# A change to a kernel

A Trainium2 kernel in Tile. Each change is traced through the code before it is run; then its result is given, and at the end why.

## The inputs

From the reference program:

~~~python
D_MODEL = 1024
BATCH = 1
SEQ = 1024
DEPTH = 2
DEC_BATCH = 8
DEC_SEQ = 4
PAST_LEN = 8192
PAGE_SIZE = 128
N_EVEN = (DEPTH + 1) // 2
N_ODD = DEPTH // 2
A_WIDTH = D_MODEL // 2
A_GROUP = 16
A_GROUPS = A_WIDTH // A_GROUP
A_STATE = 64
S5_MIN_STEP = 1e-3
S5_MAX_STEP = 1e-1
B_WIDTH = D_MODEL // 2
B_EXPAND = 128
B_HEADS = B_WIDTH // B_EXPAND
B_KDIM = B_EXPAND
B_VDIM = B_WIDTH // B_HEADS
B_CHUNK = 16
EVEN_SPLITS = tuple(int(s) for s in np.cumsum([A_WIDTH, A_WIDTH, B_WIDTH, B_WIDTH, B_WIDTH]))
EVEN_IN = 2 * A_WIDTH + 4 * B_WIDTH
C_HEAD = 64
C_HEADS = D_MODEL // C_HEAD
C_DECAY_LORA = max(32, int(round(1.8 * D_MODEL ** 0.5 / 32)) * 32)
C_AAA_LORA = max(32, int(round(1.8 * D_MODEL ** 0.5 / 32)) * 32)
C_MV_LORA = max(32, int(round(1.3 * D_MODEL ** 0.5 / 32)) * 32)
C_GATE_LORA = max(32, int(round(0.6 * D_MODEL ** 0.8 / 32)) * 32)
C_VRES_LAYERS = max(N_ODD - 1, 0)
DECAY_SCALE = math.exp(-0.5)
RMS_EPS = 1e-6
GN_EPS = 64e-5
~~~

The reference program's inputs, by name, type and shape:

~~~text
x_prompt: float32 [1, 1024, 1024]
x_sample: float32 [8, 4, 1024]
state_ssm_re: float32 [1, 8, 32, 64]
state_ssm_im: float32 [1, 8, 32, 64]
state_hgrn: float32 [1, 8, 4, 128, 128]
state_wkv: float32 [1, 8, 16, 64, 64]
state_shift: float32 [1, 8, 1024]
norm_w: float32 [2, 1024]
final_norm_w: float32 [1024]
even_w_in: float32 [1, 1024, 3072]
even_w_out: float32 [1, 1024, 1024]
ssm_lambda_re: float32 [1, 32, 64]
ssm_lambda_im: float32 [1, 32, 64]
ssm_log_step: float32 [1, 32]
ssm_b_re: float32 [1, 32, 64, 16]
ssm_b_im: float32 [1, 32, 64, 16]
ssm_c_re: float32 [1, 32, 16, 64]
ssm_c_im: float32 [1, 32, 16, 64]
ssm_d: float32 [1, 32, 16]
ssm_glu_w: float32 [1, 512, 512]
ssm_glu_b: float32 [1, 512]
hgrn_lower_bounds: float32 [1, 512]
hgrn_norm_w: float32 [1, 128]
rw_mix: float32 [1, 6, 1024]
rw_w_rkvz: float32 [1, 4, 1024, 1024]
rw_w0: float32 [1, 1024]
rw_w1: float32 [1, 1024, 64]
rw_w2: float32 [1, 64, 1024]
rw_a0: float32 [1, 1024]
rw_a1: float32 [1, 1024, 64]
rw_a2: float32 [1, 64, 1024]
rw_v0: float32 [0, 1024]
rw_v1: float32 [0, 1024, 32]
rw_v2: float32 [0, 32, 1024]
rw_g1: float32 [1, 1024, 160]
rw_g2: float32 [1, 160, 1024]
rw_k_k: float32 [1, 1024]
rw_k_a: float32 [1, 1024]
rw_r_k: float32 [1, 16, 64]
rw_ln_w: float32 [1, 1024]
rw_ln_b: float32 [1, 1024]
rw_w_o: float32 [1, 1024, 1024]
~~~

## The kernel

This version passes the check below. Parts that the changes do not touch are left out, as marked.

~~~python
import math
from contextlib import ExitStack
from functools import partial
import concourse.bass as bass
import concourse.tile as tile
from concourse import mybir
from concourse.masks import make_identity
F32 = mybir.dt.float32
F32R = mybir.dt.float32r
U32 = mybir.dt.uint32
I32 = mybir.dt.int32
AF = mybir.ActivationFunctionType
ALU = mybir.AluOpType
PSUM = bass.MemoryType.PSUM
D = 1024
SEQ = 1024
NB, NS = 8, 4
NT = SEQ + NB * NS
KT = D // 128
CH = 352
NCH = 3
UN = 2
HALF = ((0, 512, ((0, 512),)), (512, 544, ((0, 272), (272, 272))))
# ... lines 24 to 28 left out
class Builder:
    def __init__(self, tc, I, O, dbg=None):
        self.tc, self.nc, self.I, self.O = tc, tc.nc, I, O
# ... lines 32 to 37 stand in the diff
        self.rate0 = (1.2, 1.2, 1.0)
        self.wcount, self.wpool = 0, 0
        self.nzr, self.nbk, self.nxh = 5, 4, 9
    def dump(self, name, src, idx=None):
        if name in self.dbg:
            dst = self.dbg[name]
            if idx is not None:
                dst = dst[idx]
            self.nc.sync.dma_start(dst, src)
    def dma(self, out, in_):
        self.nc.sync.dma_start(out, in_)
# ... lines 49 to 51 left out
    def evac(self, out, in_, cols, bias_to=None):
        ca, cd = 110 + 0.83 * cols, 80 + 1.04 * cols
        if bias_to == "act" or (bias_to is None and self.load["act"] + ca <= self.load["dve"] + cd):
            self.load["act"] += ca
            return self.nc.scalar.activation(out, in_, AF.Copy)
        self.load["dve"] += cd
        return self.nc.vector.tensor_copy(out, in_)
    def split(self, hi, lo, x, lo_pool=False):
        self.nc.scalar.activation(hi, x, AF.Copy)
        e = self.nc.gpsimd if lo_pool else self.nc.vector
        e.tensor_tensor(out=lo, in0=x, in1=hi.bitcast(F32), op=ALU.subtract)
    def constants(self):
# ... lines 64 to 66 left out
        self.ones = cp.tile([128, 128], F32, name="ones")
        nc.vector.memset(self.ones, 1.0)
        self.eps = cp.tile([128, 1], F32, name="eps")
# ... lines 70 to 77 left out
    def rstd_rows(self, ss, n):
        nc = self.nc
        nc.scalar.activation(ss, ss, AF.Sqrt, bias=self.eps[:n], scale=1.0 / D)
        nc.vector.reciprocal(out=ss, in_=ss)
# ... lines 82 to 85 left out
        ps = self.pq.tile([128, 128], F32, tag="xs", name="bc", bufs=3)
# ... lines 87 to 89 left out
        nc, I, V = self.nc, self.I, self.nc.vector
        c0, n, cuts = HALF[hf]
# ... lines 92 to 98 left out
            ss = xp.tile([128, 2], F32, tag="ss", name="ss", bufs=2)
# ... lines 100 to 108 left out
            ps = self.pq.tile([128, KT, 32], F32, tag="xs", name="tx", bufs=3)
# ... lines 110 to 113 left out
        xs = []
        for k in range(KT):
            x = self.xx.tile([128, 554], F32, tag="xn", name="x", bufs=8)
# ... lines 117 to 134 left out
        c0, n, cuts = HALF[hf]
        xs = []
        for k in range(KT):
            x = self.xx.tile([128, 554], F32, tag="xn", name="x", bufs=8)
# ... lines 139 to 141 left out
    def proj_in(self, hf, xs, order):
        nc = self.nc
        W = self.I["even_w_in"][0]
        c0, n, cuts = HALF[hf]
# ... lines 146 to 149 left out
            def out(ps, q0, q):
                if kind in (1, 2, 5):
                    self.load["act"] += 400
                    nc.scalar.activation(ev[:, q0:q0 + q], ps, AF.Silu)
                else:
                    self.evac(ev[:, q0:q0 + q], ps, q)
# ... lines 156 to 165 left out
        G = self.nc.gpsimd
# ... lines 167 to 177 left out
        nc, I = self.nc, self.I
        T = lambda name, *sh: sp.tile([128, *sh], F32, name=name)
# ... lines 180 to 188 left out
            ps = self.pq.tile([128, 32], F32, tag="xs", name="lps", bufs=3)
# ... lines 190 to 193 left out
        V, G = nc.vector, nc.gpsimd
        V.tensor_scalar(out=lr, in0=lr, scalar1=-1e-4, scalar2=None, op0=ALU.min)
        ls = T("ls", 32)
        self.dma(ls[:1], I["ssm_log_step"])
        ps = self.pq.tile([128, 32], F32, tag="xs", name="lps", bufs=3)
        nc.tensor.matmul(ps, self.ones[:1, :], ls[:1, :], start=True, stop=True)
        step, lrs, ang, rn, r = T("step", 32), T("lrs", 32), T("ang", 32), T("rn", 32), T("r", 32)
        en, er, ep, ek = T("en", 32), T("er", 32), T("ep", 32), sp.tile([128, 32], I32, name="ek")
# ... lines 202 to 222 left out
        V.tensor_tensor(out=lrs, in0=lr, in1=step, op=ALU.mult)
        V.tensor_tensor(out=ang, in0=li, in1=step, op=ALU.mult)
# ... lines 225 to 227 left out
        V.tensor_scalar(out=lrs, in0=lrs, scalar1=8.0, scalar2=None, op0=ALU.mult)
# ... lines 229 to 232 left out
        V.tensor_scalar(out=r, in0=r, scalar1=3.1415925, scalar2=-3.1415925, op0=ALU.min, op1=ALU.max)
        sn, hs, cs = T("sn", 32), T("hs", 32), T("cs", 32)
        nc.scalar.activation(sn, r, AF.Sin)
        nc.scalar.activation(hs, r, AF.Sin, scale=0.5)
        V.tensor_tensor(out=cs, in0=hs, in1=hs, op=ALU.mult)
        V.tensor_scalar(out=cs, in0=cs, scalar1=-2.0, scalar2=1.0, op0=ALU.mult, op1=ALU.add)
# ... lines 239 to 252 left out
        V.tensor_tensor(out=pr[:, :, 1], in0=mag, in1=cs, op=ALU.mult)
        V.tensor_tensor(out=pi[:, :, 1], in0=mag, in1=sn, op=ALU.mult)
# ... lines 255 to 261 left out
        V.tensor_tensor(out=den, in0=lr, in1=lr, op=ALU.mult)
        V.tensor_tensor(out=nr, in0=li, in1=li, op=ALU.mult)
        V.tensor_tensor(out=den, in0=den, in1=nr, op=ALU.add)
        V.reciprocal(out=den, in_=den)
        V.tensor_scalar(out=nr, in0=pr[:, :, 1], scalar1=1.0, scalar2=None, op0=ALU.subtract)
        nli = T("nli", 32)
        V.tensor_scalar(out=nli, in0=li, scalar1=-1.0, scalar2=None, op0=ALU.mult)
        cmul(V, cr, ci, (nr, pi[:, :, 1]), (lr, nli))
        V.tensor_tensor(out=cr, in0=cr, in1=den, op=ALU.mult)
        V.tensor_tensor(out=ci, in0=ci, in1=den, op=ALU.mult)
# ... lines 272 to 278 left out
        V.tensor_scalar(out=self.xi, in0=self.xi, scalar1=sgn, scalar2=-1.0, op0=ALU.mult, op1=ALU.mult)
        self.gr, self.gi = K("gr", 32, 9), K("gi", 32, 9)
        V.tensor_scalar(out=self.gr, in0=pr, scalar1=sgn, scalar2=None, op0=ALU.mult)
        V.tensor_scalar(out=self.gi, in0=pi, scalar1=-1.0, scalar2=None, op0=ALU.mult)
        self.a4r, self.a4i = K("a4r", 32), K("a4i", 32)
        V.tensor_copy(self.a4r, pr[:, :, 4])
        V.tensor_scalar(out=self.a4i, in0=pi[:, :, 4], scalar1=sgn, scalar2=-1.0, op0=ALU.mult, op1=ALU.mult)
        V.tensor_scalar(out=sn, in0=sn, scalar1=sgn, scalar2=None, op0=ALU.mult)
# ... lines 287 to 321 left out
                st = sp.tile([128, 128], F32, tag="st", name="st", bufs=2)
                for c, nm in ((0, x), (64, y)):
                    self.dma(st[:, c:c + 64], I[f"state_ssm_{nm}"][0, 4 * q:4 * q + 4].rearrange("b g p -> (b g) p"))
                ps = self.pq.tile([128, 128], F32, tag="xs", name="hps", bufs=3)
# ... lines 326 to 331 left out
        nc, I = self.nc, self.I
        V, G = nc.vector, nc.gpsimd
        g0 = 8 * m + 4 * e
        gs = slice(g0, g0 + 4)
        T = lambda name, *sh, bufs=1, dt=F32: sp.tile([128, *sh], dt, tag=name, name=name, bufs=bufs)
        PS = lambda *sh: self.pq.tile([128, *sh], F32, tag="xs", name="xs", bufs=3)
# ... lines 338 to 359 left out
        ps = PS(4, 128)
# ... lines 361 to 367 left out
        ps = PS(4, 128)
# ... lines 369 to 373 left out
        V.tensor_tensor(out=dd[:16], in0=self.ident[:16, :16].unsqueeze(1).broadcast_to([16, 4, 16]),
                        in1=self.dT[:16, gs].unsqueeze(2).broadcast_to([16, 4, 16]), op=ALU.mult)
        V.tensor_tensor(out=KK[:16, :, 0:16], in0=KK[:16, :, 0:16], in1=dd[:16], op=ALU.add)
# ... lines 377 to 405 left out
        G.tensor_tensor(out=r1, in0=r1, in1=r2, op=ALU.add)
        Ht = T("Ht", 4, 128)
        V.tensor_tensor_scan(out=f2(Ht), data0=f2(dec), data1=f2(r1), initial=0.0, op0=ALU.mult, op1=ALU.add)
        m1, m2, ms = T("r1", 4, 128), T("r2", 4, 128), T("tb", 4, 128)
        G.tensor_tensor(out=m2, in0=Ht, in1=sinn, op=ALU.mult)
        V.tensor_tensor(out=m1, in0=Ht, in1=cosn, op=ALU.mult)
# ... lines 412 to 416 left out
        V.tensor_tensor(out=HP[:, :, 1:128], in0=m1[:, :, 0:127], in1=ms[:, :, 0:127], op=ALU.add)
        V.tensor_tensor(out=self.fin[:, gs].unsqueeze(2), in0=m1[:, :, 127:128], in1=ms[:, :, 127:128], op=ALU.add)
        sf, sg = self.sfin[:, :, gs], T("sg", NB, 4)
        bc = lambda t: t[:, gs].unsqueeze(1).broadcast_to([128, NB, 4])
        V.tensor_tensor(out=sf, in0=self.h0[:, :, gs], in1=bc(self.a4r), op=ALU.mult)
        V.tensor_tensor(out=sg, in0=self.h0s[:, :, gs], in1=bc(self.a4i), op=ALU.mult)
        V.tensor_tensor(out=sf, in0=sf, in1=sg, op=ALU.add)
        V.tensor_tensor(out=sf, in0=sf, in1=sinc[:].rearrange("p g b -> p b g"), op=ALU.add)
# ... lines 425 to 438 left out
        ps = self.pq.tile([128, 128], F32, tag="xs", name="fps", bufs=3)
        nc.tensor.transpose(ps[:32], self.fin, self.ident)
        ft = sp.tile([128, 128], F32, tag="st", name="st", bufs=2)
# ... lines 442 to 445 left out
            ps = self.pq.tile([128, 128], F32, tag="xs", name="fps", bufs=3)
            nc.tensor.transpose(ps, self.sfin[:, 4 * q:4 * q + 4, :].rearrange("p b g -> p (b g)"), self.ident)
            ft = sp.tile([128, 128], F32, tag="st", name="st", bufs=2)
# ... lines 449 to 452 left out
        nc, G, V = self.nc, self.nc.gpsimd, self.nc.vector
        K = lambda name, *sh, dt=F32: kp.tile([128, *sh], dt, name=name)
        f = K("cauf", 128)
        G.affine_select(out=f, in_=self.ones, pattern=[[1, 128]], compare_op=ALU.is_ge, fill=0.0, base=0,
                        channel_multiplier=-1)
# ... lines 458 to 460 left out
        G.affine_select(out=self.bm[:32], in_=self.ones[:32, :NB], pattern=[[-NS, NB]], compare_op=ALU.is_ge, fill=0.0,
                        base=0, channel_multiplier=1)
# ... lines 463 to 481 left out
    def hgrn_head(self, sp, hf, h):
# ... lines 483 to 486 left out
        W = lambda name, bufs=1: T(name, 544, bufs=bufs)[:, :n]
# ... lines 488 to 652 left out
    def heads_out(self, hf, gp):
        c0, n, cuts = HALF[hf]
# ... lines 655 to 658 left out
    def proj_out(self, hf):
        nc, V = self.nc, self.nc.vector
        c0, n, cuts = HALF[hf]
        heads, glus = self.heads[hf], self.glus[hf]
        for m in range(KT):
# ... lines 664 to 671 left out
            parts = [([x[:, 4:8] for x in w], heads), ([x[:, 0:4] for x in w], glus)]
# ... lines 673 to 683 left out
    def PS(self, *sh, tag="t"):
        return self.pq.tile([128, *sh], F32, tag=tag, name=tag, bufs=self.banks[tag])
    def weights2(self, src, nk, m=128, name="w"):
        with self.tc.high_priority():
            wh = self.wp.tile([128, nk, m], F32R, tag="wh", name=f"{name}h", bufs=2)
            wl = self.wp.tile([128, nk, m], F32R, tag="wl", name=f"{name}l", bufs=2)
            for k in range(0, nk, 4):
                ws = self.wp.tile([128, 4, m], F32, tag="ws", name=f"{name}s", bufs=2)
                if isinstance(src, tuple):
                    for i, x in enumerate(src):
                        self.dma(ws[64 * i:64 * i + 64], x[:, 128 * k:128 * k + 512].rearrange("p (k m) -> p k m", m=m))
                else:
                    self.dma(ws, src.rearrange("(k p) m -> p k m", p=128)[:, k:k + 4])
                self.wcount += 1
                self.split(wh[:, k:k + 4], wl[:, k:k + 4], ws, lo_pool=self.wcount % 8 < self.wpool)
        return wh, wl
    def stage(self, tag, *sh, dt=F32):
        return self.prep.tile([128, *sh], dt, tag=tag, name=tag, bufs=2 if tag in ("ek", "es", "ea", "er") else 1)
    def bank(self):
        return self.dp.tile([128, 512], F32, tag="d", name="dps", bufs=self.banks["d"])
    def dense2(self, parts, cuts, out, m=128):
        terms = [(u, k, v) for (wh, wl), xs in parts for k, (a, b) in enumerate(xs) for u, v in ((wh, a), (wh, b), (wl, a))]
        for c0, n in cuts:
            p = self.bank()[:m, :n]
            for i, (u, k, v) in enumerate(terms):
                self.nc.tensor.matmul(p, u[:, k, :], v[:, c0:c0 + n], start=i == 0, stop=i == len(terms) - 1)
            with self.tc.high_priority():
                out(p, c0, n)
    def norm1(self, hf, temp):
        nc, V, G, A = self.nc, self.nc.vector, self.nc.gpsimd, self.nc.scalar
        c0, n, cuts = HALF[hf]
        T = lambda tag, *sh, bufs=1: self.ev.tile([128, *sh], F32, tag=tag, name=tag, bufs=bufs)
        acc, rs = temp(), temp()
        if hf:
            hs = T("mt", 288, bufs=2)[:, 0:256].rearrange("p (k t) -> p k t", t=32)
            self.xn = []
            for k in range(KT):
                self.dma(hs[:, k], self.h1_d[k][:, SEQ:NT])
                x = self.xx.tile([128, 554], F32, tag="xn", name="xn", bufs=8)
                self.dma(x[:, 1:513], self.h1_d[k][:, c0:c0 + 512])
                self.xn.append(x)
        for k, x in enumerate(self.xn):
            sq = temp()
            A.activation(sq[:, 0:512], x[:, 1:513], AF.Square)
            if hf:
                A.activation(sq[:, 512:544], hs[:, k], AF.Square)
# ... lines 730 to 784 left out
    def pair(self, n):
        return [self.xx.tile([128, 544], F32R, tag=t, name=t, bufs=self.nxh) for t in ("xh", "xl")]
    def cut(self, t, n, m=128):
        h, l = self.pair(n)
        self.split(h[:m, :n], l[:m, :n], t[:m, :n])
        return h, l
    def mixed(self, hf, m):
        V, A = self.nc.vector, self.nc.scalar
        c0, n, cuts = HALF[hf]
        xs = []
        with self.tc.high_priority():
            for k, x in enumerate(self.xn):
                j = m * KT + k
                c, o = self.mix[:, j:j + 1], self.omix[:, j:j + 1]
                xh, xl = self.pair(n)
                for p0 in (0, 256):
                    t, y = (self.ev.tile([128, 288], F32, tag=g, name=g, bufs=2) for g in ("mt", "mx"))
                    A.activation(t[:, 0:256], x[:, 1 + p0:257 + p0], AF.Copy, scale=o)
                    V.scalar_tensor_tensor(out=y[:, 0:256], in0=x[:, p0:p0 + 256], scalar=c, in1=t[:, 0:256],
                                           op0=ALU.mult, op1=ALU.add)
                    q = 256
                    if hf and p0:
                        smp = x[:, 513:553].rearrange("p (b t) -> p b t", t=NS + 1)
                        s3 = lambda t: t[:, 256:288].rearrange("p (b t) -> p b t", t=NS)
                        A.activation(s3(t), smp[:, :, 1:5], AF.Copy, scale=o)
                        V.scalar_tensor_tensor(out=s3(y), in0=smp[:, :, 0:4], scalar=c, in1=s3(t), op0=ALU.mult, op1=ALU.add)
                        q = 288
                    self.split(xh[:, p0:p0 + q], xl[:, p0:p0 + q], y[:, :q], lo_pool=True)
                xs.append((xh, xl))
        return xs
    def lora_weights(self, names):
        with self.tc.high_priority():
            T = lambda tag: self.wp.tile([128, KT, 128], F32R, tag=tag, name=tag, bufs=2)
            plain, scaled = (T("wh"), T("wl")), (T("wh"), T("wl"))
            for k in range(0, KT, 4):
                ws, wm = (self.wp.tile([128, 4, 128], F32, tag="ws", name="ws", bufs=2) for i in range(2))
                for i, (nm, m) in enumerate(names):
                    cs = slice(64 * i, 64 * i + 64)
                    self.dma(ws[:, :, cs], self.I[f"rw_{nm}1"][0].rearrange("(k p) m -> p k m", p=128)[:, k:k + 4])
                    j = m * KT + k
                    self.nc.gpsimd.tensor_tensor(out=wm[:, :, cs], in0=ws[:, :, cs], op=ALU.mult,
                                                 in1=self.mix[:, j:j + 4].unsqueeze(2).broadcast_to([128, 4, 64]))
                for (h, l), x in ((plain, ws), (scaled, wm)):
                    self.split(h[:, k:k + 4], l[:, k:k + 4], x)
        return plain, scaled
    def plain(self, hf):
        V, A, G = self.nc.vector, self.nc.scalar, self.nc.gpsimd
        c0, n, cuts = HALF[hf]
        xs = []
# ... lines 834 to 844 left out
    def difference(self, hf):
        V, A, G = self.nc.vector, self.nc.scalar, self.nc.gpsimd
        c0, n, cuts = HALF[hf]
        xs = []
# ... lines 849 to 863 left out
    def second(self, t):
        src = self.I["rw_g2"][0, :, 128 * t:128 * t + 128]
        T = lambda tag, dt: self.gp.tile([128, 2, 128], dt, tag=tag, name=tag, bufs=1 if dt == F32 else 2)
        with self.tc.high_priority():
            ws, wh, wl = T("w2s", F32), T("w2h", F32R), T("w2l", F32R)
# ... lines 869 to 875 left out
    def product(self, ps, w, x, c0, n, first, last):
        (wh, wl), (xh, xl) = w, x
        cs = slice(c0, c0 + n)
        self.nc.tensor.matmul(ps, wh, xh[:, cs], start=first, stop=False)
        self.nc.tensor.matmul(ps, wh, xl[:, cs], start=False, stop=False)
        self.nc.tensor.matmul(ps, wl, xh[:, cs], start=False, stop=last)
    def evt(self, name="ev"):
        return self.ev.tile([128, 544], F32, tag="ev", name=name, bufs=3)
    def l1_first(self, hf):
        nc, I, V, A = self.nc, self.I, self.nc.vector, self.nc.scalar
        c0, n, cuts = HALF[hf]
        cs = slice(c0, c0 + n)
        lo = self.evt("lora")
        parts = self.lora_weights((("w", 1), ("a", 4)))
        xs = self.plain(hf), self.difference(hf)
        def first(ps, q0, q):
            A.activation(lo[0:64, q0:q0 + q], ps[0:64], AF.Tanh)
            A.activation(lo[64:128, q0:q0 + q], ps[64:128], AF.Copy)
        self.dense2(list(zip(parts, xs)), cuts, first)
        yield
        wa = self.cut(lo, n)
        later = []
        for j, m, dst, name in ((0, 0, self.r_d, "r"), (1, 2, self.k_d, "k"), (2, 3, self.v_d, "v")):
            xs = self.mixed(hf, m)
            for t in range(KT):
                w = self.weights2(I["rw_w_rkvz"][0, j, :, 128 * t:128 * t + 128], KT)
                ev = self.evt()
                self.dense2([(w, xs)], cuts, lambda ps, q0, q: self.evac(ev[:, q0:q0 + q], ps, q))
                self.dma(dst[t][:, cs], ev[:, :n])
                if name in self.dbg:
                    self.dma(self.dbg[name][t][:, cs], ev[:, :n])
                if later:
                    later.pop(0)()
                if name == "k":
                    self.key_sums(hf, t, ev[:, :n])
# ... lines 911 to 913 left out
                if name == "v" and hf:
                    self.made["v"] += 1
                yield
            if name == "r":
                wh, wl = self.weights2((I["rw_w2"][0], I["rw_a2"][0]), KT)
                for m in range(KT):
                    for r0, bias, dst, name in ((0, self.w0, self.sw_d, "sw"), (64, self.a0, self.a_d, "aa")):
                        rs, ev = slice(r0, r0 + 64), self.evt()
                        for q0, q in cuts:
                            ps = self.bank()[:, :q]
                            self.product(ps, (wh[rs, m], wl[rs, m]), (wa[0][rs], wa[1][rs]), q0, q, True, True)
                            A.activation(ev[:, q0:q0 + q], ps, AF.Sigmoid, bias=bias[:, m:m + 1])
                        self.dma(dst[m][:, cs], ev[:, :n])
                        self.dump(name, ev[:, :n], (m, slice(0, 128), cs))
                    yield
    def rwkv_ready(self, hf, b):
        got = []
        def step(p):
            if got:
                self.rwkv_mask(hf, *got.pop())
            if p < 4:
                got.append(self.rwkv_pre(hf, 4 * b + p))
            else:
                self.rwkv_inverse(hf, b)
                self.made["x"] += 1
        return [partial(step, p) for p in range(5)]
    def l1_gate(self, hf):
        nc, I, V, A = self.nc, self.I, self.nc.vector, self.nc.scalar
        c0, n, cuts = HALF[hf]
        xs = self.mixed(hf, 5)
        gs = []
# ... lines 945 to 959 left out
        for t in range(KT):
            ms = slice(128 * t, 128 * t + 128)
            w = self.weights2(I["rw_w_rkvz"][0, 3, :, ms], KT)
            ev = self.evt()
            self.dense2([(w, xs)], cuts, lambda ps, q0, q: A.activation(ev[:, q0:q0 + q], ps, AF.Silu))
            wh, wl = self.second(t)
# ... lines 966 to 1058 left out
    def rwkv_pre(self, hf, p):
# ... lines 1060 to 1063 left out
        W = self.rwv
# ... lines 1065 to 1119 left out
    def blocks(self, d, i, h):
        o = 64 * h + 32 * i
        return d[o:o + 32].rearrange("s p c t -> (p c) s t")
    def rwkv_inverse(self, hf, b):
        V, G, A = self.nc.vector, self.nc.gpsimd, self.nc.scalar
        T = lambda name, *sh: self.prep.tile([128, *sh], F32, tag=name, name=name, bufs=1)
        N, X, tm = T("sN", 32, 32), T("sX", 32, 32), T("sT", 272)
# ... lines 1127 to 1132 left out
        for j in range(31):
            n = 31 - j
            w = tm[:, 0:(j + 1) * n].rearrange("p (s t) -> p s t", t=n)
            E.tensor_tensor(out=w, in0=X[:, 0:j + 1, j:j + 1].broadcast_to([128, j + 1, n]),
                            in1=N[:, j, j + 1:32].unsqueeze(1).broadcast_to([128, j + 1, n]), op=ALU.mult)
            E.tensor_tensor(out=X[:, 0:j + 1, j + 1:32], in0=X[:, 0:j + 1, j + 1:32], in1=w, op=ALU.subtract)
        for i, h, q in quarters:
            self.dma(self.blocks(self.x_d[hf][b], i, h), X[q])
        Xn = T("sN", 32, 32)
        A.activation(Xn[:64], X[:64].rearrange("q s t -> q t s"), AF.Copy)
        for h in range(2):
            self.dma(self.xn_d[hf][b][:, h].rearrange("t p c s -> (p c) t s"), Xn[32 * h:32 * h + 32])
    def chains(self):
        so, lead = self.stagger, self.lead
        todo = [(hf, p) for hf in range(2) for p in range(KT)]
# ... lines 1148 to 1161 stand in the diff
            for i, (hf, p) in enumerate(todo):
                c = slot - so * i
                if 0 <= c + lead < 8 and (c + lead) % UN == 0:
                    self.rwkv_load(hf, p, (c + lead) // UN, st[i])
            for i in range(N):
                c = slot - so * i
                if 0 <= c < 8:
# ... lines 1169 to 1176 stand in the diff
                    advance(prep[i][(c + UN) // UN], 6 // UN, self.ahead[1])
            if slot > so * (KT - 1) + 8:
                self.half_done = True
            yield
        for g in tail:
            advance(g)
    def rwkv_load(self, hf, p, u, st):
        T = lambda name, *sh, bufs: self.ch.tile([128, *sh], F32, tag=name, name=name, bufs=bufs)
        c0, n, cuts = HALF[hf]
        cs = slice(8 * hf + UN * u, 8 * hf + UN * u + UN)
        ZB, DT = T("ZB", UN, 4, 64, bufs=self.nzr), T("DT", 2, UN, 32, bufs=self.nzr + 1)
        self.dma(ZB, self.zb_d[p][:, cs])
        if u == 0:
            if hf:
                self.dma(self.SM[p][:, 2], self.v_d[p][:, SEQ:NT])
            st["y"] = T("y", 544, bufs=3)
        v = T("v", 64 * UN, bufs=self.nbk)
        self.dma(v, self.v_d[p][:, c0 + 64 * UN * u:c0 + 64 * UN * u + 64 * UN])
        x, xn = self.x_d[hf][p // 4], self.xn_d[hf][p // 4]
        DA = T("DA", 2, UN, 32, bufs=self.nbk)
        cs = slice(UN * u, UN * u + UN)
# ... lines 1198 to 1248 left out
    def rwkv_chain(self, hf, p, st):
# ... lines 1250 to 1253 left out
        PC, y = self.PC[p], st["y"]
        S = self.SA[p] if hf else None
        hrs = [slice(64 * h, 64 * h + 64) for h in range(2)]
        mm = nc.tensor.matmul
        for u in range(8 // UN):
            ZR, BK, DT, DA, v, M, BT, L = st[u]
            Ss = []
            for c in range(UN):
# ... lines 1262 to 1281 left out
                if S is None:
                    V.tensor_scalar(out=Sn, in0=px[:, 2], scalar1=PC[:, cc:cc + 1], scalar2=None, op0=ALU.mult)
                else:
                    V.scalar_tensor_tensor(out=Sn, in0=px[:, 2], scalar=PC[:, cc:cc + 1], in1=SP, op0=ALU.mult, op1=ALU.add)
# ... lines 1286 to 1289 left out
            for c in range(UN):
                Sc = Ss[c]
                if Sc is not None:
                    for h in range(2):
                        mm(py[hrs[h], c], Sc[hrs[h]], ZR[hrs[h], c, 1], start=True, stop=False)
                for h in range(2):
                    mm(py[hrs[h], c], L[:, c, hrs[h]], M[:, c, h, 1], start=Sc is None, stop=True)
            self.evac(y[:, 64 * UN * u:64 * UN * u + 64 * UN], py[:].rearrange("p c t -> p (c t)"), 64 * UN)
# ... lines 1298 to 1308 stand in the diff
            nc.tensor.transpose(pt[:64], st["S"], self.ident)
            fs = self.ch.tile([128, 128], F32, tag="fs", name="fs", bufs=1)
# ... lines 1311 to 1342 stand in the diff
        V, G, A = nc.vector, nc.gpsimd, nc.scalar
        T = lambda name, *sh, bufs=1, dt=F32: self.ch.tile([128, *sh], dt, tag=name, name=name, bufs=bufs)
        PS = self.PS
        hrs = [slice(64 * h, 64 * h + 64) for h in range(2)]
        st = I["state_wkv"][0, :, 2 * p:2 * p + 2]
        SS = self.stage("ZB", 4, NB, 64)
        S0, Sk = SS[:, 0], self.prep.tile([128, NB, 128], F32, tag="sN", name="S0k", bufs=1)
        self.dma(S0, st.rearrange("b h v k -> (h v) b k"))
        for h in range(2):
            self.dma(Sk[:64, :, hrs[h]], st[:, h].rearrange("b v k -> v b k"))
        pt = PS(128)
        nc.tensor.transpose(pt[:NB], PC[:, 16:24], self.ident)
        pr = T("fs", 128)
        self.evac(pr[:NB], pt[:NB], 128)
        self.dma(self.pc_d[p].rearrange("h b k -> b h k"), pr[:NB].rearrange("p (h k) -> p h k", h=2))
        PX = self.prep.tile([128, 2, NB, 64], F32, tag="sX", name="PB", bufs=1)
# ... lines 1359 to 1400 left out
        for i in range(NS - 1):
# ... lines 1402 to 1406 left out
            V.tensor_tensor(out=u, in0=x, in1=ps, op=ALU.subtract)
# ... lines 1408 to 1413 left out
        V.tensor_tensor(out=y[:, 512:544], in0=ZS[:, 32:64], in1=ps, op=ALU.add)
        ps = PS(NB, 64)
        nc.tensor.matmul(ps, L, BKm, start=True, stop=True)
        V.tensor_tensor(out=S0, in0=S0, in1=ps, op=ALU.add)
        G.tensor_tensor(out=S0, in0=S0, in1=PB, op=ALU.mult)
        self.dma(O["s_wkv"][0, :, 2 * p:2 * p + 2].rearrange("b h v k -> (h v) b k"), S0)
        yield
    def l1_out(self, hf):
# ... lines 1422 to 1467 stand in the diff
            yield
    def build(self):
# ... lines 1470 to 1476 left out
        self.h1_d = [dt(f"h1{m}", [128, NT]) for m in range(KT)]
        self.o_d = [dt(f"o{m}", [128, NT]) for m in range(KT)]
# ... lines 1479 to 1486 left out
        with tc.tile_pool(name="cst", bufs=1) as self.cp:
# ... lines 1488 to 1490 left out
            self.w0, self.a0 = self.vec(I["rw_w0"][0], "w0"), self.vec(I["rw_a0"][0], "a0")
            self.fw = self.vec(I["final_norm_w"], "fw")
            self.glub = self.vec(I["ssm_glu_b"][0], "glub")
            self.l1_small()
            with ExitStack() as st:
                self.pools(st)
                with ExitStack() as aux:
                    first = self.layer0(aux)
                with tc.tile_pool(name="rwk", bufs=1) as rk, ExitStack() as aux:
                    self.l1_pools(aux)
                    self.rwkv_constants(rk)
                    self.l1_constants(rk)
                    self.layer1(first)
    def run(self, *gs, back=None):
        left = [[0.0, 1.0 / r, g] for g, r in gs]
        if back:
            left.append([0.0, 1.0 / back[1], back[0]])
        while any(not back or x[2] is not back[0] for x in left):
            x = min(left, key=lambda x: x[0])
            x[0] += x[1]
            if next(x[2], self) is self:
                left.remove(x)
    def layer0(self, st):
        tc = self.tc
        P = lambda name, st, **kw: st.enter_context(tc.tile_pool(name=name, bufs=1, **kw))
        self.pq = P("l0ps", st, space=PSUM)
        self.keep, hk, hp = P("l0k", st), P("hgk", st), P("hg", st)
        self.rbc = [self.keep.tile([128, 544], F32, name=f"rbc{i}") for i in range(2)]
        self.done, self.xn = set(), []
        order = [b + h for h in range(4) for b in (12, 8, 16, 20)] + list(range(4, 8))
        with ExitStack() as s5:
            kp = P("s5k", s5)
            with ExitStack() as t:
# ... lines 1524 to 1526 left out
                for _ in self.proj_in(1, x1, range(4)):
# ... lines 1528 to 1551 left out
        with ExitStack() as t:
            gp = P("glu", t)
            first = self.l1_first(0)
            self.heads, self.glus = ([], []), ([], [])
            def rest():
# ... lines 1557 to 1562 left out
                yield from glus[0]
                while not ready(1):
# ... lines 1565 to 1567 left out
                yield from self.proj_out(0)
                self.norm1(0, lambda: gp.tile([128, 544], F32, tag="n", name="n", bufs=3))
                yield from glus[1]
                yield from self.proj_out(1)
            self.run((rest(), 1), (hgrn, self.rate0[2]))
        return first
    def layer1(self, first):
        tc, nc = self.tc, self.nc
# ... lines 1576 to 1582 stand in the diff
        self.norm1(1, lambda: self.ch.tile([128, 544], F32, tag="y", name="temp", bufs=3))
        self.run((gate, 1))
        self.half_done = False
        def second_half():
            yield from self.l1_first(1)
            yield from self.l1_gate(1)
# ... lines 1589 to 1596 stand in the diff
        "rw_w0", "rw_w1", "rw_w2", "rw_a0", "rw_a1", "rw_a2", "rw_g1", "rw_g2", "rw_k_k", "rw_k_a", "rw_r_k",
        "rw_ln_w", "rw_ln_b", "rw_w_o"]
_OUTS = {"y_prompt": (1, 1024, 1024), "y_sample": (8, 4, 1024), "p_re": (1, 1, 32, 64), "p_im": (1, 1, 32, 64),
         "p_hgrn": (1, 1, 4, 128, 128), "p_wkv": (1, 1, 16, 64, 64), "p_shift": (1, 1, 1024), "s_re": (1, 8, 32, 64),
         "s_im": (1, 8, 32, 64), "s_hgrn": (1, 8, 4, 128, 128), "s_wkv": (1, 8, 16, 64, 64), "s_shift": (1, 8, 1024)}
def kernel(**inputs):
    import numpy as np
    from concourse import bacc
    from concourse.bass_utils import run_bass_kernel_spmd
    nc = bacc.Bacc("TRN2", target_bir_lowering=False, num_devices=1)
    arrays, I, O = {}, {}, {}
    for name in _INS:
        a = np.ascontiguousarray(inputs[name])
        arrays[f"in_{name}"] = a
        I[name] = nc.dram_tensor(f"in_{name}", a.shape, mybir.dt.from_np(a.dtype), kind="ExternalInput").ap()
# ... lines 1612 to 1617 left out
~~~

## The check

Each version is built for the chip and then run in the instruction-level simulator with its race detector on. The run must end, and the outputs must be finite and agree with the reference within bounds. A version can fail by a data race, a semaphore race, a deadlock, NaN or inf, wrong values, a read of memory that it has not written, or a refusal by the build. The simulator fills memory that was never written with NaN and refuses most reads of bytes that still belong to an earlier tile. Tile gives a tile its slot at its first write; tiles of one tag take their slots in the order in which the code first writes them, while other ready work may be reordered; a deadlock over slots is found when the kernel is built.

## Change 1, to the kernel above

~~~diff
--- before.py
+++ after.py
@@ -32,6 +32,7 @@
         self.dbg = dbg or {}
         self.load = {"act": 0.0, "dve": 0.0}
         self.sub_dve = ((0, 0), (0, 1), (1, 0), (1, 1))
+        self.early = 4
         self.stagger, self.lead, self.rate = 4, 4, 1.2
         self.banks = {"d": 2, "m": 2, "t": 2}
         self.ahead = (0, 0, 0)
@@ -1148,14 +1149,15 @@
         st = [dict() for _ in todo]
         prep = [[self.rwkv_prep(hf, p, u, st[i]) for u in range(8 // UN)] for i, (hf, p) in enumerate(todo)]
         chain = [self.rwkv_chain(hf, p, st[i]) for i, (hf, p) in enumerate(todo)]
-        tail = [self.rwkv_tail(hf, p, st[i]) for i, (hf, p) in enumerate(todo)]
+        side = [self.rwkv_side(hf, p, st[i]) for i, (hf, p) in enumerate(todo)]
+        tail = [self.rwkv_tail(hf, p, st[i], side[i]) for i, (hf, p) in enumerate(todo)]
         def advance(g, n=1000, ahead=0):
             with self.tc.high_priority(offset=ahead):
                 for _ in range(n):
                     if next(g, self) is self:
                         return
         N = len(todo)
-        for slot in range(-lead, so * (N - 1) + 12):
+        for slot in range(-lead, so * (N - 1) + 10):
             while any(hf and (c == -lead and (self.made["v"] <= p or self.made["x"] < 3 + p // 4) or c == 8 and self.made["g"] <= p)
                       for (hf, p), c in ((x, slot - so * i) for i, x in enumerate(todo))):
                 yield
@@ -1169,8 +1171,11 @@
                     advance(prep[i][c // UN], ahead=self.ahead[1])
                     advance(chain[i], 1, self.ahead[0])
             for i in range(N):
-                if slot - so * i >= 8:
+                c = slot - so * i
+                if c >= 8:
                     advance(tail[i], 4, self.ahead[2])
+                elif c >= self.early:
+                    advance(side[i], 3)
             for i in range(N):
                 c = slot - so * i
                 if -UN <= c < 8 - UN:
@@ -1298,11 +1303,34 @@
             st["S"] = S
             st[u] = None
             yield
-    def rwkv_tail(self, hf, p, st):
+    def rwkv_side(self, hf, p, st):
+        c0, n, cuts = HALF[hf]
+        V = self.nc.vector
+        bon, v = (self.prep.tile([128, 544], F32, tag=x, name=x, bufs=2)[:, :n] for x in ("ek", "es"))
+        st["bon"] = bon, v
+        for t, d in ((bon, self.rk_d), (v, self.v_d)):
+            self.dma(t, d[p][:, c0:c0 + n])
+        self.within(n, cuts, bon, self.blkr, lambda cs, ps: V.tensor_tensor(out=v[:, cs], in0=v[:, cs], in1=ps, op=ALU.mult))
+        yield
+        if hf:
+            yield from self.rwkv_sample(p, self.SM[p], self.PC[p], st["y"])
+    def within(self, n, cuts, x, ones, each, lo_pool=True):
+        h, l = (self.prep.tile([128, 544], F32R, tag=t, name=t, bufs=1)[:, :n] for t in ("e2", "e1"))
+        self.split(h, l, x, lo_pool=lo_pool)
+        for q0, q in cuts:
+            cs = slice(q0, q0 + q)
+            ps = self.PS(q)
+            self.nc.tensor.matmul(ps, ones, h[:, cs], start=True, stop=False)
+            self.nc.tensor.matmul(ps, ones, l[:, cs], start=False, stop=True)
+            each(cs, ps)
+    def rwkv_tail(self, hf, p, st, side):
         nc, I, O = self.nc, self.I, self.O
         V, G, A = nc.vector, nc.gpsimd, nc.scalar
         c0, n, cuts = HALF[hf]
         c1 = lambda t: t[:, p:p + 1]
+        g = self.prep.tile([128, 544], F32, tag="ea", name="ea", bufs=2)[:, :n]
+        self.dma(g, self.g_d[p][:, c0:c0 + n])
+        yield from side
         W, y = self.rwv, st["y"][:, :n]
         if hf:
             pt = self.PS(128)
@@ -1311,32 +1339,25 @@
             self.evac(fs[:64], pt[:64], 128)
             self.dma(O["p_wkv"][0, 0, 2 * p:2 * p + 2].rearrange("h v k -> v h k"), fs[:64].rearrange("p (h k) -> p h k", h=2))
             yield
-            yield from self.rwkv_sample(p, self.SM[p], self.PC[p], y)
         if "y_rw" in self.dbg:
             self.dma(self.dbg["y_rw"][p][:, c0:c0 + n], y)
-        T = lambda name, dt=F32: self.prep.tile([128, 544], dt, tag=name, name=name, bufs=1 if name[1].isdigit() else 2)[:, :n]
-        bon, v, g = T("ek"), T("es"), T("ea")
-        for t, d in ((bon, self.rk_d), (v, self.v_d), (g, self.g_d)):
-            self.dma(t, d[p][:, c0:c0 + n])
-        def within(x, ones, each):
-            h, l = T("e2", F32R), T("e1", F32R)
-            self.split(h, l, x, lo_pool=True)
-            for q0, q in cuts:
-                cs = slice(q0, q0 + q)
-                ps = self.PS(q)
-                nc.tensor.matmul(ps, ones, h[:, cs], start=True, stop=False)
-                nc.tensor.matmul(ps, ones, l[:, cs], start=False, stop=True)
-                each(cs, ps)
-        within(bon, self.blkr, lambda cs, ps: V.tensor_tensor(out=v[:, cs], in0=v[:, cs], in1=ps, op=ALU.mult))
-        within(y, self.blkmr, lambda cs, ps: V.tensor_tensor(out=y[:, cs], in0=y[:, cs], in1=ps, op=ALU.subtract))
+        bon, v = st["bon"]
+        last = hf and p == KT - 1
+        self.within(n, cuts, y, self.blkmr, lambda cs, ps: V.tensor_tensor(out=y[:, cs], in0=y[:, cs], in1=ps, op=ALU.subtract),
+                    not last)
         rst = bon
         self.lnexp(A.activation(rst, y, AF.Square))
-        within(rst, self.blkmr, lambda cs, ps: A.activation(rst[:, cs], ps, AF.Ln, bias=self.gneps))
+        self.within(n, cuts, rst, self.blkmr, lambda cs, ps: A.activation(rst[:, cs], ps, AF.Ln, bias=self.gneps), not last)
         A.activation(rst, rst, AF.Exp, scale=-0.5)
         V.scalar_tensor_tensor(out=y, in0=y, scalar=c1(W["ln_w"]), in1=rst, op0=ALU.mult, op1=ALU.mult)
         V.scalar_tensor_tensor(out=y, in0=y, scalar=c1(W["ln_b"]), in1=v, op0=ALU.add, op1=ALU.add)
-        G.tensor_tensor(out=y, in0=y, in1=g, op=ALU.mult)
-        self.dma(self.o_d[p][:, c0:c0 + n], y)
+        (V if last else G).tensor_tensor(out=y, in0=y, in1=g, op=ALU.mult)
+        if hf and p >= 4 and self.direct:
+            self.made["cut"].append(self.cut(y, n))
+        else:
+            self.dma(self.o_d[p][:, c0:c0 + n], y)
+        if hf:
+            self.made["o"] += 1
         yield
     def rwkv_sample(self, p, SM, PC, y):
         nc, I, O, pp = self.nc, self.I, self.O, self.pq
@@ -1422,46 +1443,56 @@
         nc, V, G, A = self.nc, self.nc.vector, self.nc.gpsimd, self.nc.scalar
         c0, n, cuts = HALF[hf]
         T = lambda tag, *sh, bufs=1: self.ev.tile([128, *sh], F32, tag=tag, name=tag, bufs=bufs)
-        xs = []
-        for k in range(KT):
-            t = self.evt("o")
-            self.dma(t[:, :n], self.o_d[k][:, c0:c0 + n])
-            xs.append(self.cut(t, n))
-        yield
         acc = self.stage("er", 544)
         hs = []
-        for m in range(KT):
-            w = self.weights2(self.I["rw_w_o"][0, :, 128 * m:128 * m + 128], KT)
-            h = self.xx.tile([128, 554], F32, tag="xn", name="h2", bufs=8)
-            self.dma(h[:, :n], self.h1_d[m][:, c0:c0 + n])
-            self.dense2([(w, xs)], cuts, lambda ps, q0, q: V.tensor_tensor(
-                out=h[:, q0:q0 + q], in0=h[:, q0:q0 + q], in1=ps, op=ALU.add))
-            sq = self.evt("sq")
-            A.activation(sq[:, :n], h[:, :n], AF.Square)
-            if m == 0:
-                V.tensor_copy(acc[:, :n], sq[:, :n])
-            else:
-                V.tensor_tensor(out=acc[:, :n], in0=acc[:, :n], in1=sq[:, :n], op=ALU.add)
-            V.tensor_scalar(out=h[:, :n], in0=h[:, :n], scalar1=self.fw[:, m:m + 1], scalar2=None, op0=ALU.mult)
-            hs.append(h)
+        groups = ((0, 4), (4, 8)) if hf else ((0, 8),)
+        for k0, k1 in groups:
+            while hf and self.made["o"] < k1:
+                yield
+            xs = self.made["cut"] if k0 else []
+            for k in range(k0 + len(xs), k1):
+                t = self.evt("o")
+                self.dma(t[:, :n], self.o_d[k][:, c0:c0 + n])
+                xs.append(self.cut(t, n))
             yield
-        for i in range(5 if hf else 4):
-            q = 128 if i < 4 else 32
-            p0 = 128 * i
-            ss = self.ev.tile([128, 1], F32, tag="ss", name="ss", bufs=2)
-            ps = self.PS(1)
-            nc.tensor.matmul(ps[:q], acc[:, p0:p0 + q], self.ones[:, 0:1], start=True, stop=True)
-            V.tensor_copy(ss[:q], ps[:q])
-            self.rstd_rows(ss[:q], q)
+            for m in range(KT):
+                w = self.weights2(self.I["rw_w_o"][0, 128 * k0:128 * k1, 128 * m:128 * m + 128], k1 - k0)
+                if k0 == 0:
+                    h = self.xx.tile([128, 554], F32, tag="xn", name="h2", bufs=8)
+                    self.dma(h[:, :n], self.h1_d[m][:, c0:c0 + n])
+                    hs.append(h)
+                h = hs[m]
+                self.dense2([(w, xs)], cuts, lambda ps, q0, q: V.tensor_tensor(
+                    out=h[:, q0:q0 + q], in0=h[:, q0:q0 + q], in1=ps, op=ALU.add))
+                if k1 == KT:
+                    sq = self.evt("sq")
+                    A.activation(sq[:, :n], h[:, :n], AF.Square)
+                    if m == 0:
+                        V.tensor_copy(acc[:, :n], sq[:, :n])
+                    else:
+                        V.tensor_tensor(out=acc[:, :n], in0=acc[:, :n], in1=sq[:, :n], op=ALU.add)
+                    V.tensor_scalar(out=h[:, :n], in0=h[:, :n], scalar1=self.fw[:, m:m + 1], scalar2=None, op0=ALU.mult)
+                if hf == 0 and m == KT - 1:
+                    self.direct = True
+                yield
+        ss = self.ev.tile([128, 8], F32, tag="ss", name="ss", bufs=2)
+        ps = self.PS(8)
+        blocks = [(i, 128 * i, 128 if i < 4 else 32) for i in range(5 if hf else 4)]
+        for i, p0, q in blocks:
+            nc.tensor.matmul(ps[:q, i:i + 1], acc[:, p0:p0 + q], self.ones[:, 0:1], start=True, stop=True)
+        for q, i in ((128, slice(0, 4)), (32, slice(4, 5)))[:1 + hf]:
+            A.activation(ss[:q, i], ps[:q, i], AF.Sqrt, bias=self.eps[:q], scale=1.0 / D)
+            V.reciprocal(out=ss[:q, i], in_=ss[:q, i])
+        for i, p0, q in blocks:
             for f in range(2):
                 o = T("ev", 544, bufs=3)[:, 0:512]
                 ps = self.bank()
                 for j in range(4):
                     nc.tensor.transpose(ps[:q, 128 * j:128 * j + 128], hs[4 * f + j][:, p0:p0 + q], self.ident)
                 if f:
-                    A.activation(o[:q], ps[:q], AF.Copy, scale=ss[:q])
+                    A.activation(o[:q], ps[:q], AF.Copy, scale=ss[:q, i:i + 1])
                 else:
-                    V.tensor_scalar(out=o[:q], in0=ps[:q], scalar1=ss[:q], scalar2=None, op0=ALU.mult)
+                    V.tensor_scalar(out=o[:q], in0=ps[:q], scalar1=ss[:q, i:i + 1], scalar2=None, op0=ALU.mult)
                 dst = (self.O["y_prompt"][0, c0 + p0:c0 + p0 + 128] if i < 4 else
                        self.O["y_sample"].rearrange("b t d -> (b t) d"))
                 self.dma(dst[:, 512 * f:512 * f + 512], o[:q])
@@ -1576,7 +1607,8 @@
         self.blkr, self.blkmr = (self.ch.tile([128, 128], F32R, name=x) for x in ("blkr", "blkmr"))
         nc.vector.tensor_copy(self.blkr, self.blk)
         nc.vector.tensor_copy(self.blkmr, self.blkm)
-        self.made = {"v": 0, "g": 0, "x": 0}
+        self.made = {"v": 0, "g": 0, "x": 0, "o": 0, "cut": []}
+        self.direct = False
         self.run((first, 1))
         gate = self.l1_gate(0)
         next(gate)
@@ -1589,8 +1621,8 @@
             while not self.half_done:
                 yield
             yield from self.l1_out(0)
+            yield from self.l1_out(1)
         self.run((second_half(), 1), (self.chains(), self.rate))
-        self.run((self.l1_out(1), 1))
 _INS = ["x_prompt", "x_sample", "state_ssm_re", "state_ssm_im", "state_hgrn", "state_wkv", "state_shift", "norm_w",
         "final_norm_w", "even_w_in", "even_w_out", "ssm_lambda_re", "ssm_lambda_im", "ssm_log_step", "ssm_b_re",
         "ssm_b_im", "ssm_c_re", "ssm_c_im", "ssm_d", "ssm_glu_w", "ssm_glu_b", "hgrn_norm_w", "rw_mix", "rw_w_rkvz",
~~~

### Trace

1. The hunks, in order.
- `__init__`: adds `self.early = 4`.
- `chains`: makes `side` generators and passes each to its tail. The range ends at +10 instead of +12. `side[i]` is advanced 3 steps per slot for 4 <= c < 8.
- `rwkv_side`: tags "ek" and "es" (bufs 2), the bonus product, then `rwkv_sample` for hf = 1.
- `within` becomes a method: tags "e2", "e1", PSUM tag "t".
- `rwkv_tail`: "ea" first, then the rest of `side`. For hf = 1 and p >= 4 with `self.direct`, the result goes to `made["cut"]` instead of `o_d`.
- `l1_out`: two K groups for hf = 1, and one `ss` [128, 8] with one PSUM tile.
- `layer1`: `made["o"]`, `made["cut"]`, `direct`; `l1_out(1)` moves into `second_half`.

2. Shortened range. For the last pair (i = 15), slots end at 4*15+9 = 69, so c reaches 9. Whatever remains runs under `for g in tail: advance(g)`, which steps up to 1000 times. Nothing is lost.

3. Side before tail, hf = 0. `side` has one yield; at c = 4 the first `next` reaches it and the second ends it. At c = 8 `yield from side` on the exhausted generator returns at once. `half_done` is set when slot > 36, and pair 7 reaches c = 8 at slot 36, so all hf = 0 writes to `o_d` are emitted before `l1_out(0)` loads them.

4. Are the side's inputs written by c = 4? `v_d[p]` for hf = 1 is gated at c = -4 by `made["v"] <= p`, and `made["x"]` gates the pair behind `rwkv_inverse`, which follows the `rwkv_pre` calls of that block. `g_d` is still loaded only in the tail, behind the c == 8 gate. The writer of `rk_d` is in left-out lines. `st["y"]` is created by `rwkv_load` at u == 0, c = -4. The sample writes columns 512:544 while the chain writes 0:512, and Tile orders overlapping accesses to one tile.

5. Can the longer hold of "ek"/"es" deadlock? `bon` of pair i lives from c = 4 to the tail at c = 8. Pair i+1 reaches c = 4 in the slot where pair i reaches c = 8; the tail loop visits i first, so for hf = 0 the earlier tile's last reader is already emitted. For hf = 1 the side gets 12 steps before c = 8. Two buffers cover the remaining overlap. A cycle could come from `rwkv_prep` if it used these tags for u = 3, emitted after `bon`. Its body is left out, so the printed lines show no such cycle.

6. Does the sample interleave badly with `rwkv_inverse` on "sN" and "sX" (bufs 1)? The sample creates `Sk` then `PX` with no yield between in the printed lines, and the inverse is emitted whole. Both first take sN before sX, and the inverse takes sN again for `Xn` with no tile of the sample between, so no crossed order shows. "y" has 3 buffers: the pairs at c = 8 and 4 hold two, and the pairs at c = 0 and -4 have not written yet.

7. `l1_out` norm. `ps[:q, i:i + 1]` receives five single matmuls with start and stop, in separate columns. The Trainium skill's page on PSUM says `first_mm` clears bits and not data, and nothing accumulates afterwards, so each column keeps its sum. Reads are [:128, 0:4] and [:32, 4:5], exactly what was written. ScalarE may read PSUM. `V` in place of `G` for the last product uses SBUF operands and is legal.

8. Weights and slots. `weights2` with `k1 - k0` = 4 runs one load of 4 blocks; `dense2` reads k = 0..3. `hs` is filled when k0 == 0 and reused. `acc` is written only when k1 == KT, starting with the copy at m == 0. The hf = 1 "xh"/"xl" demand is 4 + 4 = 8 pairs, against 9 slots; while `l1_out(0)` holds 8, one direct cut still fits.

9. The cut list. `xs = self.made["cut"]`, then `range(k0 + len(xs), k1)`. With all four direct, the range is empty; with none, it loads 4..7. If `direct` flips between p = 4 and p = 7, the list is a suffix: for [5, 6, 7] the loop would load `o_d[7]`, whose hf = 1 columns nobody wrote. Can it flip there?

10. `run` gives second_half call j the time j-1 and chains call k the time (k-1)/1.2. Slot s is call s+5, hence time (s+4)/1.2 without stalls. In `l1_first(1)`: call 1; r 2..9; the w/a block 10..17; k 18..25; v 26..33. `made["v"]` = 1 arrives at time 25, before slot 28 at 26.7. The `later` lines are left out; no stall follows from the printed gates.

11. `l1_gate(1)` shows at least one early yield (`next(gate)` on its twin) and a loop over 8 t. With exactly one early yield and one per t, it uses calls 34..42. `half_done` comes after slot 37, time 34.2, so `l1_out(0)` yields at call 43 and its m loop runs calls 44..51. `self.direct = True` falls in call 51, time 50. Pair (1, 4) reaches c = 8 at slot 56, time 60/1.2 = 50. On a tie `min` takes the first entry, second_half.

12. Rounding could break that tie. 1/1.2 rounds to slightly above 5/6, and accumulation between 32 and 64 rounds each addition up, outweighing the rounding down between 16 and 32; the sum lands just above 50. `direct` is therefore set before the tail of p = 4. Leftover sample steps would only delay the cut further. An additional yield in lines 945 to 959 would flip it late, but those lines are unseen.

13. Group 0 of `l1_out(1)` waits for `made["o"]` >= 4 and group 1 for 8, so each source is emitted before its load. No wait circles: the tails do not wait on `l1_out`.

14. Weighing. The riskiest new access is `made["cut"]` read as a prefix of 4..7; the line that closes it is `self.direct = True` at m == KT - 1, which the count puts just ahead of slot 56. The margin is thin and rests on an unseen yield count; a late flip would read unwritten `o_d`. No certain fault follows from the printed lines, so the forecast is a pass.

Verdict before the run: it passes the check (chance of passing: 60 in 100).

### Result

The version produced NaN or inf.

~~~text
NonfiniteError: o7_112 has 69632 nan elements, 100%
~~~

## Trying a fix

Step 9 found this fault; steps 11 and 12 likely miscounted the flip. 69632 is 128 * 544: the unwritten hf = 1 half of `o_d[7]`, loaded when `made["cut"]` is a suffix. Loads must cover the missing leading pairs, wherever `direct` flips.

~~~diff
--- before.py
+++ after.py
@@ -1450,9 +1450,11 @@
             while hf and self.made["o"] < k1:
                 yield
-            xs = self.made["cut"] if k0 else []
-            for k in range(k0 + len(xs), k1):
+            direct = self.made["cut"] if k0 else []
+            xs = []
+            for k in range(k0, k1 - len(direct)):
                 t = self.evt("o")
                 self.dma(t[:, :n], self.o_d[k][:, c0:c0 + n])
                 xs.append(self.cut(t, n))
+            xs += direct
             yield
             for m in range(KT):
~~~

The loop now loads exactly the leading pairs that went to `o_d`, and the direct cuts follow, so each tile meets its own block of `rw_w_o`. The tile count stays at 4 + 4 pairs of "xh"/"xl" against 9 slots, and the number of loads is unchanged. What remains is a fault that the NaN hid, in the final norm or in the split tail; the printed lines show none. Chance of passing: 88 in 100.

The patched version passed the check.

The run confirms that the patch removes the NaN with outputs in bounds; it was not run on a chip. It cures the fault for any length of the list and keeps the direct cuts, the two K groups and the overlap. It adds no wait. That steps 11 and 12 "likely miscounted the flip" rests on left-out lines for where the count went wrong. The failing run shows that `direct` flipped after the tail of p = 4 had tested it; neither run shows the exact step. The printed lines show no other place to mend.

## Why change 1 failed

The rule is that a load of float data from a DRAM tile needs an earlier write of the same bytes. The check's NaN fill applies it to DRAM here. The list is always a suffix of pairs 4 to 7, because the flag only goes from false to true and the tails finish in order of p, while `range(k0 + len(xs), k1)` takes it for a prefix.

The list need not hold three pairs: with [7] alone the loop would load 5, 6 and 7 and also fail first on the last of them. The message does not tell the two cases apart; three is likely.

Before the change every tail wrote `o_d[p]`, and `l1_out(1)` was run only after `chains` had ended. A chip would be harmed: the code reads unwritten DRAM, and sources would meet the wrong weight blocks.

The trace in hindsight. Step 9 found the exact fault, "for [5, 6, 7] the loop would load `o_d[7]`", and steps 10 to 14 then argued it away. Step 11 assumed exactly one early yield in the gate and one per t, and step 12 let an exact tie at time 50 be broken by an unworked rounding claim. The printed code supports neither as a protection: `self.direct` and the tails of p = 4 to 7 belong to two generators, and no line waits so that the flag precedes p = 4. By the trace's own count, one additional step on the `second_half` side makes the list partial. Step 12's conclusion, "`direct` is therefore set before the tail of p = 4", is false for the failing run: had it held, the list would have held all four pairs and `o_d[7]` would not have been loaded.

Step 13 is false where it says "each source is emitted before its load". `self.made["o"] += 1` also runs on the branch that only appends to `made["cut"]`, so the wait for 8 does not prove that `o_d[4]` to `o_d[7]` were written. Step 14 names a line that "closes" the access, though that line only sets the flag; it does not order it against the tails. The patched version leaves the flag and the counter as they were and passes, because its load range is now right whenever the flag flips.

To carry over. When a flag flipped by one generator diverts results of another from DRAM into a list, check that the reader's indices hold for every flip time that the code allows, and do not take a progress counter that both branches raise as proof of a write.
